# A change to a kernel

A Trainium2 kernel in raw Bass. Each change is traced through the code before it is run; then its result is given, and at the end why.

## The inputs

From the reference program:

~~~python
D_MODEL = 1024
BATCH = 1
SEQ = 1024
DEPTH = 1
N_Q_HEADS = 8
N_KV_HEADS = 2
HEAD_DIM = 64
WINDOW = 128
ATTN_BLOCK = WINDOW
ROPE_THETA = 10000.0
MLSTM_HEADS = 4
MLSTM_HEAD_DIM = 128
MLSTM_CHUNK = 64
CONV_WIDTH = 4
D_FF = -(-8 * D_MODEL // (3 * 256)) * 256
NORM_EPS = 1e-6
ATTN_Q_WIDTH = N_Q_HEADS * HEAD_DIM
ATTN_KV_WIDTH = N_KV_HEADS * HEAD_DIM
MLSTM_WIDTH = MLSTM_HEADS * MLSTM_HEAD_DIM
IN_SPLIT_SIZES = (ATTN_Q_WIDTH, ATTN_KV_WIDTH, ATTN_KV_WIDTH,
                  MLSTM_WIDTH, MLSTM_WIDTH, MLSTM_WIDTH, MLSTM_WIDTH,
                  MLSTM_HEADS, MLSTM_HEADS, D_MODEL, D_MODEL)
IN_WIDTH = sum(IN_SPLIT_SIZES)
RET_HEADS = 8
DSA_HEADS = 8
RET_WIDTH = RET_HEADS * HEAD_DIM
DSA_WIDTH = DSA_HEADS * HEAD_DIM
MIX_WIDTH = RET_WIDTH + DSA_WIDTH
IDX_HEADS = 8
IDX_DIM = 64
TOPK_MAX = 256
RET_CHUNK = 128
Q_BLOCK = 128
D_FF_2 = 2816
CONV_WIDTH_2 = 3
EPS = 1e-6
_drawn_inputs = setup_inputs
def setup_inputs(seed=0):
    out = dict(first_inputs(seed))
    for name, value in second_inputs(seed + 1).items():
        if name != "x":
            out[name + "_2"] = value
    return out
def setup_inputs(seed=0):
    import zlib
    import numpy as np
    out = dict(_drawn_inputs(seed))
    spreads = {}
    factors = {'conv_b': 8.0,
     'attn_sinks': 7.722,
     'mix_norm_post_2': 4.027,
     'ffn_norm_pre_2': 3.753,
     'ffn_norm_post_2': 5.511,
     'conv_b_2': 7.57}
    for name, (base, spread) in spreads.items():
        noise = np.random.default_rng([zlib.crc32(name.encode()), seed]).standard_normal(out[name].shape)
        drawn = base * np.exp(spread * noise) if base else spread * noise
        out[name] = __import__('jax').numpy.asarray(drawn.astype(out[name].dtype))
    for name, factor in factors.items():
        out[name] = (out[name] * factor).astype(out[name].dtype)
    return out
~~~

## The kernel

This version passes the check below. Parts that the changes do not touch are left out, as marked.

~~~python
import itertools
import numpy as np
from contextlib import ExitStack
import concourse.bass as bass
from concourse import mybir
F32 = mybir.dt.float32
R32 = mybir.dt.float32r
I32 = mybir.dt.int32
ALU = mybir.AluOpType
ACT = mybir.ActivationFunctionType
AX = mybir.AxisListType
P = 128
SEQ = 1024
D = 1024
TB = SEQ // P
KD = D // P
HALF = SEQ // 2
# ... lines 18 to 20 left out
MH, MD = 4, 128
FF = 2816
FT = FF // P
# ... lines 24 to 32 left out
    def __init__(self, eng, sem):
        self.eng, self.sem, self.base, self.k, self.i, self.per = eng, sem, 0, 0, None, 0
# ... lines 35 to 45 left out
        at = self.base + self.k
        self.eng.wait_ge(self.sem, at if self.i is None else self.i * self.per + at)
class Core:
    def __init__(self, nc, dram):
        self.nc, self.dram, self.n, self.sems, self.cursor = nc, dram, 0, [], 0
        self.base = -(-nc.sbuf_base // 64) * 64
# ... lines 52 to 55 left out
    def renew_sems(self):
        self.nc.clear_and_free_semaphores(self.sems)
        self.nc.all_engine_barrier()
        self.sems = []
    def lay(self, kb, name, shape, dt=F32):
        self.n += 1
        return self.nc.alloc_sbuf_tensor_at(f"sb_{name}_{self.n}", shape, dt, offset=self.base + int(kb * 1024))
    def sb(self, scope, name, shape, dt=F32):
        at = self.cursor
# ... lines 65 to 70 left out
    core.cursor = min(core.cursor, at)
class Pair:
    def __init__(self, hi, lo):
        self.hi, self.lo = hi, lo
# ... lines 75 to 77 left out
    def __init__(self, core, kb, name):
        self.parts = [Pair(core.lay(kb + 32 * n, f"{name}_hi{n}", [P, KD, HALF], R32), core.lay(kb + 32 * n + 16, f"{name}_lo{n}", [P, KD, HALF], R32))
                      for n in range(2)]
# ... lines 81 to 85 left out
    nc.tensor.matmul(out, stationary.hi, moving.hi, start=start, stop=False)
    nc.tensor.matmul(out, stationary.hi, moving.lo, start=False, stop=False)
    return nc.tensor.matmul(out, stationary.lo, moving.hi, start=False, stop=stop)
# ... lines 89 to 92 left out
def in_chunks(eng, round_, chain=None, per=0):
# ... lines 94 to 108 left out
        wv = dr["w_ada"].rearrange("a (k p) n -> p (a k) n", p=P)
# ... lines 110 to 112 left out
            def _(act):
                angles.sines(act)
                act.wait_ge(x_got, 16 * TB)
                for t in range(TB):
                    nc.scalar.activation(junk[:, :], x_sb[:, t, :], ACT.Square, scale=D ** -0.5, accum_out=ms[:, t:t + 1]).then_inc(squared, 1)
                    act.wait_ge(squared, t + 1)
            @block.sync
            def _(sp):
                for n in range(2 * KD):
                    if n == 8:
                        for t in range(TB):
                            sp.dma_start(x_sb[:, t, :], dr["x"][0, t * P:(t + 1) * P, :]).then_inc(x_got, 16)
                    if n >= 8:
                        sp.wait_ge(wa_used, n - 7)
                    sp.dma_start(wt[:, n % 8, :], wv[:, n % KD, n // KD * D:(n // KD + 1) * D]).then_inc(wa_got[n % 8], 16)
# ... lines 128 to 147 left out
            def _(pe):
                for j in range(2):
                    pe.wait_ge(acc_ready, j + 1)
                    for n in range(KD):
                        last = nc.tensor.matmul(core.ps[:, 0, j * KD + n:j * KD + n + 1],
                                                acc[:, j, n * P:(n + 1) * P], cst["ones"][:, 0:1], start=True, stop=True)
                    last.then_inc(summed, 1)
class LateMod:
    PARTS = 4
    def __init__(self, core, wt, acc, modc, cst, col, hf_gain, post):
        self.core, self.wt, self.acc, self.modc, self.cst, self.col = core, wt, acc, modc, cst, col
        self.hf_gain, self.post = hf_gain, post
        self.got = [core.sem(f"late_got{u}") for u in range(4)]
        self.used, self.ready, self.summed = (core.sem(n) for n in ("late_used", "late_ready", "late_summed"))
        self.wv = core.dram["w_ada"].rearrange("a (k p) n -> p (a k) n", p=P)
# ... lines 163 to 189 left out
        nc, modc, col = self.core.nc, self.modc, self.col
# ... lines 191 to 195 left out
def norm_phase(core, x_sb, h, gain, shift, cst, ms, load=None):
# ... lines 197 to 206 left out
            def _(sp):
                if load:
                    sp.dma_start(*load).then_inc(loaded, 16)
                    sp.wait_ge(loaded, 16)
            @block.gpsimd
            def _(pool):
                nc.gpsimd.tensor_scalar(rs[:, :], ms[:, :], EPS, 1.0, ALU.add, ALU.mult).then_inc(root, 1)
                pool.wait_ge(root, 1)
                nc.gpsimd.tensor_tensor(rs[:, :], rs[:, :], cst["minus_half"], ALU.pow).then_inc(root, 1)
                for n in range(2 * KD):
                    pool.wait_ge(val_ready, n + 1)
                    nc.gpsimd.tensor_scalar(h.half(n % KD, n // KD).hi, val[:, n % RING, :], 1.0, 0.0,
                                            ALU.mult, ALU.add).then_inc(hi_done, 1)
            @block.scalar
            def _(act):
                for n in range(2 * KD):
                    k = n % KD
                    act.wait_ge(turned, n + 1)
                    if n >= RING:
                        act.wait_ge(split_done, n - RING + 1)
                    nc.scalar.activation(val[:, n % RING, :], core.ps[:, n % 8, :], ACT.Identity, scale=gain[:, k:k + 1],
                                         bias=shift[:, k:k + 1] if shift is not None else 0.0).then_inc(val_ready, 1)
            @block.vector
            def _(dve):
                dve.wait_ge(root, 2)
                for t in range(TB):
                    nc.vector.tensor_scalar(x_sb[:, t, :], x_sb[:, t, :], rs[:, t:t + 1], None, ALU.mult).then_inc(y_ready, 1)
                for n in range(2 * KD):
                    part = h.half(n % KD, n // KD)
                    dve.wait_ge(val_ready, n + 1)
                    dve.wait_ge(hi_done, n + 1)
                    nc.vector.tensor_tensor(part.lo, val[:, n % RING, :], part.hi.bitcast(F32), ALU.subtract).then_inc(split_done, 1)
                dve.wait_ge(split_done, 2 * KD)
            @block.tensor
            def _(pe):
                for n in range(2 * KD):
                    k, hf = n % KD, n // KD
                    if n >= 8:
                        pe.wait_ge(val_ready, n - 7)
                    for t in range(4):
                        if k == 0:
                            pe.wait_ge(y_ready, hf * 4 + t + 1)
                        last = nc.tensor.transpose(core.ps[:, n % 8, t * P:(t + 1) * P],
                                                   x_sb[:, hf * 4 + t, k * P:(k + 1) * P], cst["ident"])
                    last.then_inc(turned, 1)
# ... lines 252 to 256 left out
        def _(sp):
            for dst, src in loads:
                sp.dma_start(dst, src).then_inc(got, 16)
            sp.wait_ge(got, 16 * len(loads))
        @block.vector
        def _(dve):
            if cst:
                nc.vector.memset(cst["ones"], 1.0).then_inc(set_, 1)
                dve.wait_ge(set_, 1)
class Angles:
    def __init__(self, core, scope, cst, pos, cos, sin, zeros):
        self.nc, self.cst, self.pos, self.cos, self.sin, self.zeros = core.nc, cst, pos, cos, sin, zeros
        self.posf = core.sb(scope, "posf", [P, TB])
        self.ang = core.sb(scope, "ang", [P, TB, HD // 2])
        self.turns = core.sb(scope, "turns", [P, 2, TB, HD // 2])
        self.rest = core.sb(scope, "rest", [P, 2, TB, HD // 2])
        self.reduced, self.waves = core.sem("reduced"), core.sem("waves")
# ... lines 274 to 278 left out
        for part in self.zeros:
# ... lines 280 to 284 left out
        for w, ahead in ((0, 0.25), (1, 0.0)):
# ... lines 286 to 302 left out
def rows_phase(core, h, wv, chunks, cos, sin, cst, late=None):
    nc = core.nc
    with ExitStack() as scope:
        raw = core.sb(scope, "w_raw", [P, KD, 512])
# ... lines 307 to 467 left out
L = P
LANES = (0, 32, 64, 96)
class Gates:
    def __init__(self, core, places, if_rows, b_i, b_f, cst, lane, b, gcol, dec, v_ones):
        self.core, self.nc, self.cst, self.if_rows, self.b_i, self.b_f = core, core.nc, cst, if_rows, b_i, b_f
        self.lane, self.b, self.gcol, self.dec, self.v_ones = lane, b, gcol, dec, v_ones
        self.i_row, self.f_row, self.a_row, self.logf, self.m = (
            core.lay(kb, n, [MH, SEQ]) for n, kb in zip(("i_row", "f_row", "abs_f", "logf", "m"), places))
        small = core.lay(places[5], "gate_small", [MH, 3 * TB])
        self.mprev, self.last_less, self.dec_row = (small[:, n * TB:(n + 1) * TB] for n in range(3))
        (self.turned, self.abs_ready, self.exp_out, self.ln_done, self.rows_ready, self.exp_done, self.g_turned) = (core.sem(n) for n in (
            "gates_turned", "abs_ready", "gate_exp", "ln_done", "gate_rows_ready", "gate_exps", "g_turned"))
        self.chunk = lambda a: a.rearrange("p (n l) -> p n l", l=L)
        self.each = lambda a: a.unsqueeze(2).to_broadcast([MH, TB, L])
# ... lines 482 to 528 left out
        for q, at in enumerate(LANES):
# ... lines 530 to 545 left out
def window_phase(core, at, h, wv, qT, kT, v, sink, yaT, taps, conv_bias, qkT, soT, gates_of, cst):
    nc, lay = core.nc, core.lay
    n_qk, n_o = 2 * MH, MH
    M, U = n_qk + n_o, 2 * TB
    raw = lay(at["raw"], "w_raw", [P, 2, KD, P])
# ... lines 551 to 555 left out
    small = lay(at["mask"] + 2, "small", [P, 6, 2, 4])
    mx, neg, sd, es, den, part = (small[:, n] for n in range(6))
# ... lines 558 to 563 left out
    ps = lambda j: core.ps[:, 2 * j:2 * j + 2, :].rearrange("p b n -> p (b n)")
# ... lines 565 to 567 left out
        def _(sp):
            for m in range(M + 1):
                if m >= 2:
                    sp.wait_ge(split_done, m - 1)
                sp.dma_start(raw[:, m % 2], wv[:, :, column(m):column(m) + P]).then_inc(w_got[m % 2], 16)
        @block.gpsimd
        def _(pool):
            for m in range(M + 1):
                pool.wait_ge(w_got[m % 2], 16 * (m // 2 + 1))
                if m >= 2:
                    pool.wait_ge(mm_done, 2 * m - 2)
                split_tile(nc, pool, passed, hi_done, m + 1, raw[:, m % 2], w[:, m % 2], split_done)
# ... lines 580 to 613 left out
                        last = nc.tensor.transpose(core.ps[:, 6 + c, j * P:(j + 1) * P], pr[:, u % 2, j, c * P:(c + 1) * P], cst["ident"])
# ... lines 615 to 627 left out
                    last = nc.tensor.transpose(core.ps[:, 7, j * P:(j + 1) * P], ob[:, 2 * j:2 * j + 2, :], cst["ident"])
# ... lines 629 to 759 left out
def recurrent_phase(core, at, h, wv, wba, wbm, qT, kT, v, R, gcol, dec, yaT, soT, w_norm, ya, ym, mT, spill, next_w, cst):
    nc, lay = core.nc, core.lay
    E, KB = MD + 1, MH
    STEPS, EVERY, M = 2 * KD * KD, 12, 2 * KD
    raw = lay(at["raw"], "gate_raw", [P, KD, P])
# ... lines 765 to 771 left out
    sq, small = lay(at["sq"], "square", [P, MH, MD]), lay(at["sq"] + 2, "head_sums", [P, 2, MH])
# ... lines 773 to 787 left out
    with nc.Block() as block:
# ... lines 789 to 887 left out
                    last = nc.tensor.transpose(core.ps[:, 4, hd * MD:(hd + 1) * MD], kT[:, hd, n * L:(n + 1) * L], cst["ident"])
# ... lines 889 to 915 left out
                    last = nc.tensor.transpose(core.ps[:, 2, hd * MD:(hd + 1) * MD], v[:, n, hd, 0:MD], cst["ident"])
# ... lines 917 to 946 left out
        def _(dve):
# ... lines 948 to 1000 left out
            def gated(n):
                dve.wait_ge(h_turned, n + 1)
                for hd in range(MH):
                    part = soT[:, hd, n * L:(n + 1) * L]
# ... lines 1005 to 1104 left out
class Up:
    CONV, UNITS = 2, 2
    def __init__(self, core, at, h, wg, wu, spill, late, next_w, conv=None):
        self.core, self.nc, self.h, self.sources, self.spill, self.late, self.conv = core, core.nc, h, (wg, wu), spill, late, conv
        base, more_at = at
        lay = core.lay
        self.y = lay(base + 96, "gate_up", [P, 2, 2, SEQ])
        self.raw = lay(base + 112, "w_raw", [P, 2, KD, P])
# ... lines 1113 to 1134 left out
        (self.pair_sum, self.pair_hi, self.pair_lo, self.m_done, self.copied, self.part, self.gate_done, self.conv_base, self.conv_taps, self.pool_pair) = (
            core.sem(n) for n in ("pair_sums", "pair_hi_done", "pair_lo_done", "m_done", "copied", "part", "gate_done", "conv_base", "conv_taps", "pool_pair"))
        self.pair_got, self.spilled = ([core.sem(f"{n}{j}") for j in range(2)] for n in ("pair_got", "act_spilled"))
        self.next_got, self.next_hi_done, self.next_done, self.ring_got, self.placed = (core.sem(n) for n in ("next_got", "next_hi_done", "next_done", "ring_got", "placed"))
        self.rounds = FT // 2 - self.CONV
# ... lines 1140 to 1150 left out
    def next_first(self):
        two = lambda a: a.rearrange("p (c n) -> p c n", c=2)
        return Pair(two(self.next.hi[:, :]), two(self.next.lo[:, :]))
    def in_rounds(self, eng, body):
# ... lines 1155 to 1160 stand in the diff
                lambda: h.half(4 + k, 0), lambda: h.half(k, 1))[p]()
    def block(self, s, row, col):
        return self.pairs_raw[:, s, 4 * col:4 * col + 4, row * P:(row + 1) * P]
    def factors(self, s, p):
        a = lambda row, col: self.block(s, row, col)
        return ((a(0, 0), a(1, 1), ALU.add), (a(1, 0), a(1, 1), ALU.add), (a(0, 0), a(0, 1), ALU.add), (a(1, 0), a(0, 0), ALU.subtract),
                (a(0, 1), a(1, 1), ALU.subtract), (a(1, 1), None, None), (a(0, 0), None, None))[p]
    def out_tile(self, s, row, half):
        return self.y[:, row, s, half * HALF:(half + 1) * HALF]
    def summed(self, n):
        h, k, kind = self.h, n % 4, n // 4
# ... lines 1172 to 1178 stand in the diff
                sp.dma_start(self.raw[:, s], src[:, :, 2 * P + j * P:3 * P + j * P]).then_inc(self.w_got[s], 16)
        def spill(tile_no, done, j):
            sp.wait_ge(self.act_done, done)
# ... lines 1182 to 1192 left out
        def at_end():
# ... lines 1194 to 1198 left out
            for k in range(4):
                sp.dma_start(self.ring[:, k, :], self.spill[:, k, 0:HALF]).then_inc(self.ring_got, 16)
# ... lines 1201 to 1208 left out
            for j in range(2):
                spill(bass.ds(i * 2 + (2 * self.CONV + j), 1), i * 2 + (2 * self.CONV + j + 1), j)
# ... lines 1211 to 1217 stand in the diff
        a, b, op = self.factors(s, p)
        src = a if op is None else self.tmp[:, (5 * s + p) % 2, :].rearrange("p (k c) -> p k c", c=P)
        self.nc.gpsimd.tensor_tensor(self.wp.lo[:, p], src, self.wp.hi[:, p].bitcast(F32), ALU.subtract).then_inc(self.pair_lo, 1)
# ... lines 1221 to 1229 left out
        nc.gpsimd.tensor_scalar(self.units[:, 0], closing.cst["ident"], 1.0, 0.0, ALU.mult, ALU.add)
        nc.gpsimd.tensor_scalar(self.units[:, 1], closing.cst["ident"], -1.0, 0.0, ALU.mult, ALU.add).then_inc(self.units_made, 1)
# ... lines 1232 to 1246 left out
        nc, core, h = self.nc, self.core, self.h
        def first(n, hf, turned=()):
# ... lines 1249 to 1307 left out
    def sum_high(self, act, n):
# ... lines 1309 to 1312 left out
        self.nc.scalar.activation(dest.hi, t, ACT.Copy).then_inc(self.sum_hi, 1)
    def high(self, act, i, s, p):
        a, b, op = self.factors(s, p)
        act.wait_ge(self.m_done, i * 14 + (7 * s + p + 1))
# ... lines 1317 to 1319 left out
        else:
            if p < self.by_dve:
                act.wait_ge(self.pair_sum, i * (2 * self.by_dve) + (self.by_dve * s + p + 1))
            else:
# ... lines 1324 to 1330 stand in the diff
            at = lambda row: slice(i * 2 + (row * 2 * FT + s * FT + j), i * 2 + (row * 2 * FT + s * FT + j) + 1)
            act.wait_ge(self.read, 2 * i + j + 1)
# ... lines 1333 to 1335 left out
            if i and not s:
                act.wait_ge(self.act_done, 2 * (i - 1) + j + 1)
            nc.scalar.activation(y[:, j, s], self.banks(j, s), ACT.Identity, scale=taps[:, at(2)], bias=bias[:, at(0)]).then_inc(self.base_done, 1)
# ... lines 1339 to 1357 left out
        for j, (first, end) in enumerate(self.shares()):
# ... lines 1359 to 1374 left out
        def one(i, last):
            for s in range(2):
# ... lines 1377 to 1389 left out
                act.wait_ge(self.part, i * 16 + (8 * s + 2))
# ... lines 1391 to 1395 left out
                free(0)
# ... lines 1397 to 1402 stand in the diff
                    if self.conv:
                        taps, bias = self.conv
                        at = lambda row: bass.ds(i * 2 + (row * 2 * FT + s * FT + 2 * self.CONV + j), 1)
                        if not s:
                            act.wait_ge(self.act_done, i * 2 + (2 * self.CONV - 1 + j))
                        nc.scalar.activation(self.z[:, j], y[:, j, s], ACT.Identity, scale=taps[:, at(2)], bias=bias[:, at(0)]).then_inc(self.conv_base, 1)
# ... lines 1409 to 1444 left out
    def dve(self, dve):
# ... lines 1446 to 1460 left out
        def old(i, j, before=lambda: None):
# ... lines 1462 to 1472 left out
            up = y[:, j, 1] if conv else self.banks(j, 1)
# ... lines 1474 to 1478 left out
        for j, (first, end) in enumerate(self.shares()):
# ... lines 1480 to 1488 left out
        def one(i, last):
            for s in range(2):
# ... lines 1491 to 1524 left out
                for j in range(2):
# ... lines 1526 to 1534 left out
                    if s:
# ... lines 1536 to 1538 left out
                        else:
                            dve.wait_ge(self.part, i * 16 + (16 + 7 + j))
                        up = self.z[:, j] if conv else y[:, j, 1]
                        if last:
                            nc.vector.tensor_tensor(self.ring[:, 4 + j, :], up[:, 0:HALF], y[:, j, 0, 0:HALF], ALU.mult).then_inc(self.placed, 1)
                            nc.vector.tensor_tensor(self.late[:, FT - 2 + j, :], up[:, HALF:], y[:, j, 0, HALF:], ALU.mult).then_inc(self.act_done, 1)
                        else:
                            nc.vector.tensor_tensor(y[:, j, 1], up, y[:, j, 0], ALU.mult).then_inc(self.act_done, 1)
        self.in_rounds(dve, one)
        dve.wait_ge(self.act_done, FT)
# ... lines 1549 to 1562 stand in the diff
        small = lay(at["small"] + 2, "sums", [P, 5 * TB])
        self.ssq = small[:, 0:2 * TB].rearrange("p (t c) -> p t c", c=2)
        self.rs, self.ms, self.rs2 = (small[:, n * TB:(n + 1) * TB] for n in (2, 3, 4))
        if h is not None:
            self.val = [[lay(kb + 2 * n, f"val{n}", [P, HALF]) for n in range(many)] for kb, many in ((at["val"], 2), (at["a"][0], len(late_banks)))]
        self.xin = [lay(kb, f"x_in{n}", [P, 4, D]) if kb is not None else mix[:, 0:4, :] for n, kb in enumerate(at["x"])]
# ... lines 1569 to 1571 left out
        self.stored = [core.sem(f"stored{n}") for n in range(2)]
# ... lines 1573 to 1604 left out
    def highs(self, u):
        return 2 * u - (1 if u and self.first else 0)
# ... lines 1607 to 1612 left out
    def split_high(self, act, u):
        nc = self.nc
        src, a, raw, w = self.parts(u)
        if u >= (3 if self.first else 2):
# ... lines 1617 to 1623 stand in the diff
            act.wait_ge(self.act_got[0][k % 4], 16 * (k // 4))
        nc.scalar.activation(a.hi, src, ACT.Copy).then_inc(self.split_hi, 1)
        if u == 0 and self.first:
# ... lines 1627 to 1636 stand in the diff
            pool.sem_inc(self.w_lo, 1)
            return
        pool.wait_ge(self.split_hi, self.highs(u) + 2)
        self.nc.gpsimd.tensor_tensor(w.lo, raw, w.hi.bitcast(F32), ALU.subtract).then_inc(self.w_lo, 1)
    def product(self, eng, i):
        if i in (7, 11, 15):
            eng.wait_ge(self.k_done, (i // 4) * self.kt)
        else:
            eng.wait_ge(self.prod_done, i + 1 - (i > 7) - (i > 11))
    def load_act(self, sp, k, hf):
        spill, dest = self.acts
        if not hf:
            sp.wait_ge(self.a_lo, k - 3)
        sp.dma_start(dest(k, hf), spill[:, k, hf * HALF:(hf + 1) * HALF]).then_inc(self.act_got[hf][k % 4], 16)
    def sp(self, sp, ahead=None):
        kt = self.kt
        for u in range(kt):
            self.load(sp, u)
            if self.acts and 4 <= u + 2 < kt - 2:
                self.load_act(sp, u + 2, 0)
            if self.acts and u % 2 == 0:
                self.load_act(sp, u // 2, 1)
            if u == 3:
                for t in range(4):
                    sp.dma_start(self.xin[0][:, t, :], self.x_dram[0, t * P:(t + 1) * P, :]).then_inc(self.x_got[t], 16)
            if ahead:
                ahead(u)
        for v in range(2 * kt):
            self.load(sp, kt + v)
            if self.acts and kt // 2 + v < kt - 2:
                self.load_act(sp, kt // 2 + v, 1)
            if v == (18 if self.x_in_rows else 4):
                sp.wait_ge(self.a_lo, kt)
                if self.x_in_rows:
                    sp.wait_ge(self.turned, KD)
                    sp.wait_ge(self.stored[0], 64)
                for t in range(4, TB):
                    sp.dma_start(self.xin[1][:, t - 4, :], self.x_dram[0, t * P:(t + 1) * P, :]).then_inc(self.x_got[t], 16)
# ... lines 1675 to 1678 left out
    def store(self, sp, half):
        for t in range(4 * half, 4 * half + 4):
            sp.wait_ge(self.x_done, t + 1)
            sp.dma_start(self.out_dram[0, t * P:(t + 1) * P, :], self.mix[:, t, :]).then_inc(self.stored[half], 16)
    def step(self, pe, u):
        first, many = (0, 8) if u < self.kt else (8 + (u - self.kt) // self.kt * 4, 4)
        self.products(pe, u, range(first, first + many)).then_inc(self.k_done, 1)
    def products(self, pe, u, places):
        kt, nc = self.kt, self.nc
        k, slot = self.at_step(u)
        pe.wait_ge(self.a_lo, u + 1)
        pe.wait_ge(self.w_lo, u + 1)
        stage = 0 if u < kt else 1 + (u - kt) // kt
        for i in places:
            t, c = self.place(i)
            if k == 0 and i == 6:
                pe.wait_ge(self.gg_ready, 1)
            if k == 0 and stage == 1:
# ... lines 1697 to 1702 stand in the diff
                done.then_inc(self.prod_done, 1)
        return done
    def pe(self, pe):
# ... lines 1706 to 1714 stand in the diff
            self.products(pe, u, range(6, 8)).then_inc(self.k_done, 1)
        for u in range(2, 3 * kt):
            self.step(pe, u)
            if 10 <= u - kt < 14 and self.h is not None:
                self.turn(pe, 2 * (u - kt - 10))
                self.turn(pe, 2 * (u - kt - 10) + 1)
# ... lines 1721 to 1732 left out
    def take(self, dve, i):
        t, c = self.place(i)
        self.product(dve, i)
        part = slice(c * HALF, (c + 1) * HALF)
# ... lines 1737 to 1743 left out
    def scale_row(self, dve, t):
        dve.wait_ge(self.rooted, t // 4 + 1)
        dve.wait_ge(self.stored[t // 4], 64)
        self.nc.vector.tensor_scalar(self.mix[:, t, :], self.mix[:, t, :], self.rs2[:, t:t + 1], None, ALU.mult).then_inc(self.y_ready, 1)
    def scale_row_late(self, act, t):
        act.wait_ge(self.rooted, 2)
        act.wait_ge(self.stored[1], 64)
        self.nc.scalar.activation(self.mix[:, t, :], self.mix[:, t, :], ACT.Copy, scale=self.rs2[:, t:t + 1]).then_inc(self.y_ready, 1)
    def value(self, n):
        return self.val[n // KD][n % KD % len(self.val[n // KD])][:, :]
    def low(self, dve, n):
        part = self.h.half(n % KD, n // KD)
        dve.wait_ge(self.val_ready, n + 1)
        dve.wait_ge(self.hi_made, n + 1)
# ... lines 1758 to 1772 stand in the diff
                self.split_a(dve, kt + v + 2)
            if v == -1:
# ... lines 1775 to 1806 left out
    def new_square(self, act, t):
        act.wait_ge(self.x_done, t + 1)
        act.wait_ge(self.squared, self.new_square_no(t) - 1)
        self.nc.scalar.activation(self.junk[:, :], self.mix[:, t, :], ACT.Square, scale=D ** -0.5,
                                  accum_out=self.ms[:, t:t + 1]).then_inc(self.squared, 1)
    def shape(self, act, n):
        k, ring = n % KD, len(self.val[n // KD])
        act.wait_ge(self.turned, n + 1)
        if k >= ring:
# ... lines 1816 to 1824 stand in the diff
                self.split_high(act, kt + v + 2)
            if v == -1:
# ... lines 1827 to 1855 left out
        nc, at = self.nc, slice(4 * half, 4 * half + 4)
# ... lines 1857 to 1862 left out
    def pool(self, pool, ahead=None):
# ... lines 1864 to 1869 stand in the diff
        for v in range(-2, 2 * kt):
# ... lines 1871 to 1882 left out
    def pool_tail(self, pool):
# ... lines 1884 to 1890 stand in the diff
            def ahead(u):
                if u in (1, 2, 4, 6):
# ... lines 1893 to 1913 stand in the diff
                if u in (1, 3, 5, 7):
                    up.split_first(pool, u // 2)
            pool.sem_inc(up.split_done, 2)
# ... lines 1917 to 1943 stand in the diff
    kt = closing.kt
    early = COS = 2 * TB * HD
    raw = [lay(base + 4 + 2 * n, f"iq_raw{n}", [P, W]) for n in range(3)]
# ... lines 1947 to 1973 left out
    with nc.Block() as block:
        @block.sync
        def _(sp):
            def ahead(u):
                v = u - kt
                if v == 16:
                    sp.wait_ge(closing.a_lo, kt)
                    sp.dma_start(tables[:, 0:COS], tables_dram[:, 0:COS]).then_inc(tables_got, 16)
                if v in range(18, 34, 2):
                    k = (v - 18) // 2
                    if k >= 3:
                        sp.wait_ge(wi_lo, k - 2)
                    sp.dma_start(raw[k % 3][:, :], wv[:, k, OFF_IQ:OFF_IK]).then_inc(raw_got[k % 3], 16)
# ... lines 1987 to 2032 left out
                        last = nc.tensor.transpose(core.ps[:, at, j * P:(j + 1) * P], rs[:, t % 2, j * P:(j + 1) * P], cst["ident"])
# ... lines 2034 to 2036 left out
                        last = nc.tensor.transpose(core.ps[:, at, q * P:(q + 1) * P], q_rows[:, 4 * a + q, :, :].bitcast(F32), cst["ident"])
# ... lines 2038 to 2113 left out
        def _(dve):
            chain = Chain(dve, own)
            def ahead(u):
                if u - kt in range(20, 36, 2):
                    k = (u - kt - 20) // 2
                    dve.wait_ge(wi_hi, k + 1)
                    nc.vector.tensor_tensor(wi.lo[:, k, :], raw[k % 3][:, :], wi.hi[:, k, :].bitcast(F32), ALU.subtract).then_inc(wi_lo, 1)
            def rope(n):
# ... lines 2122 to 2125 left out
                lo = sin[:, t:t + 1, 0:HD // 2].to_broadcast([P, heads, HD // 2])
# ... lines 2127 to 2154 left out
            def add_up(n):
                t, q = units[n]
                part = bias[:, AT[t]:AT[t] + SPAN[t]]
# ... lines 2158 to 2203 left out
        def _(act):
            def ahead(u):
                if u - kt in range(20, 36, 2):
                    k = (u - kt - 20) // 2
                    act.wait_ge(raw_got[k % 3], 16 * (k // 3 + 1))
                    nc.scalar.activation(wi.hi[:, k, :], raw[k % 3][:, :], ACT.Copy).then_inc(wi_hi, 1)
# ... lines 2210 to 2300 left out
SPAN = [(t + 1) * P for t in range(TB)]
AT = [sum(SPAN[:t]) for t in range(TB)]
# ... lines 2303 to 2309 left out
class TopK:
    def __init__(self, core, scope, bias, tops):
        self.core, self.nc, self.bias, self.tops = core, core.nc, bias, tops
        self.cand, self.later, self.fell = (core.sb(scope, n, [P, NP_], I32) for n in ("cand", "later", "fell"))
        self.sign, self.cnt, self.need = (core.sb(scope, n, [P, NP_]) for n in ("sign", "cnt", "need"))
        at = core.cursor
        self.masks = core.sb(scope, "masks", [P, sum(SPAN[t] for t in PICKED)], mybir.dt.bfloat16)
        self.eq, self.cum = (core.lay(at / 1024 + 4 * n, name, [P, SEQ]) for n, name in enumerate(("eq", "cum")))
        self.gt = core.sb(scope, "gt", [P, SEQ], mybir.dt.bfloat16)
        self.masked, self.counted, self.above, self.summed, self.chosen, self.joined, self.marked, self.signed, self.cut = (core.sem(n) for n in (
            "masked", "counted", "above", "summed", "chosen", "joined", "marked", "signed", "cut"))
# ... lines 2321 to 2346 left out
        nc, at, cols = self.nc, self.value(self.cand), slice(group.start, group.stop)
# ... lines 2348 to 2382 left out
        self.nc.scalar.activation(self.span(self.gt, j), self.span(self.gt, j), ACT.Copy, accum_out=self.cnt[:, j:j + 1]).then_inc(self.summed, 1)
# ... lines 2384 to 2397 left out
class Retention:
    def __init__(self, core, scope, mixT, qT, v_d, k_d, kr, vr, gr, sw, cst):
        self.core, self.nc, self.cst, self.mixT, self.qT = core, core.nc, cst, mixT, qT
# ... lines 2401 to 2423 left out
            last = self.nc.tensor.transpose(self.core.ps[:, 3, j * P:(j + 1) * P], self.kr[:, r % 2, j * P:(j + 1) * P], self.cst["ident"])
# ... lines 2425 to 2434 left out
        nc, ps, vr = self.nc, self.core.ps, self.heads(self.vr[:, r % 2, :])
# ... lines 2436 to 2454 left out
            last = self.nc.tensor.transpose(self.core.ps[:, 3, j * P:(j + 1) * P], self.gr[r % 3][:, j * P:(j + 1) * P], self.cst["ident"])
# ... lines 2456 to 2476 left out
        src = self.core.ps[:, 3, :].rearrange("p (j c) -> p j c", c=P)
        return self.nc.scalar.activation(self.kc[:, :, :], src, ACT.Copy)
    def outputs_out(self, r):
        src = self.core.ps[:, 3, :].rearrange("p (j c) -> p j c", c=P)
# ... lines 2481 to 2513 left out
class Sparse:
    def __init__(self, core, at, small_at, q_tiles, k_parts, av, bias, attT, cst, marked):
        lay = core.lay
        self.core, self.nc, self.q_tiles, self.k_parts, self.av, self.bias, self.attT, self.cst = core, core.nc, q_tiles, k_parts, av, bias, attT, cst
        self.sc, self.pr = lay(at, "scores", [P, 2, SEQ]), lay(at + 8, "probs", [P, 2, SEQ])
        self.pT, self.ob = lay(at + 16, "probs_T", [P, 2, TB, P]), lay(at + 24, "out_rows", [P, 4, RH, HD])
        small = lay(small_at, "sparse_small", [P, 4 + 2 * RH])
# ... lines 2521 to 2537 left out
        for at in range(0, SPAN[t], HALF):
# ... lines 2539 to 2634 left out
def spread_phase(core, h, wv, cos, sin, cst, bias, retention_of, spill, q_rows, q_tiles, tops, sparse_of, first_w, next_w, next_raw, next_first):
# ... lines 2636 to 2640 left out
    with ExitStack() as scope:
# ... lines 2642 to 2683 left out
        with nc.Block() as block:
# ... lines 2685 to 2856 left out
            def _(dve):
# ... lines 2858 to 2860 left out
                def rope(n):
# ... lines 2862 to 2869 left out
                    lo = sin[:, t:t + 1, 0:HD // 2].to_broadcast([P, RH, HD // 2])
# ... lines 2871 to 2967 left out
            def _(act):
                def highs(c, first, last):
                    for k in range(first, last):
                        n = c * KD + k
                        act.wait_ge(raw_got[n % 4], 16 * (n // 4 + n % 4 // 2))
                        if c:
                            act.wait_ge(k_used, (c - 1) * KD + k + 1)
                        nc.scalar.activation(w.hi[:, k, :], raw[:, n % 4, :], ACT.Copy).then_inc(hi_done, 1)
# ... lines 2976 to 3072 left out
def block_kernel(nc, dram, out, const_names, ret_names):
    tile_of = lambda w: w.rearrange("a (k p) n -> p (a k) n", p=P)
# ... lines 3075 to 3077 left out
    H, FREE, X = 7.5, 7.5 + 64, 7.5 + 160
    with ExitStack() as ctx:
# ... lines 3080 to 3084 left out
        stream = [nc.dram_tensor(f"stream{n}", [1, SEQ, D], F32, kind="Internal").ap() for n in range(3)]
# ... lines 3086 to 3095 left out
        col = by_name.__getitem__
# ... lines 3097 to 3131 left out
        recurrent_phase(core, dict(raw=FREE + 98, w=w_tiles, wb_raw=FREE + 32.5, wb=FREE + 52.5, sg=(FREE + 62, FREE + 134.25), work=FREE + 122, sq=FREE + 52.5),
# ... lines 3133 to 3135 left out
                        nc.dram_tensor("gates_kept", [2 * KD, P, HALF], F32, kind="Internal").ap(), tile_of(dram["w_out"])[:, 0, :], cst)
        two = lambda a: a.rearrange("p k c -> p (k c)").rearrange("p (c n) -> p c n", c=2)
        core.renew_sems()
        act_kept = nc.dram_tensor("act_kept", [FT, P, SEQ], F32, kind="Internal").ap().rearrange("k p n -> p k n")
# ... lines 3140 to 3143 left out
        up = Up(core, (FREE, FREE + 16), h, tile_of(dram["w_ffn_gate"]), tile_of(dram["w_ffn_up"]), act_kept, act_late,
# ... lines 3145 to 3169 left out
        spill = [nc.dram_tensor(f"spill{n}", [1, SEQ, RH * HD], F32, kind="Internal").ap() for n in range(2)]
# ... lines 3171 to 3175 left out
        next_first = Pair(lay(FREE + 81.5, "next_hi", [P, 2, HALF], R32), lay(FREE + 85.5, "next_lo", [P, 2, HALF], R32))
# ... lines 3177 to 3180 left out
        core.renew_sems()
        closing = Closing(core, dict(raw=H + 32, w=H + 40, gain=H + 56, small=H + 60, a=(FREE + 58.5, FREE + 66.5), val=FREE + 90.5, x=(H, FREE + 2.5)),
                          lambda k, hf: retT[:, hf, k, :] if k < 4 else attT[:, k - 4, hf * HALF:(hf + 1) * HALF], KD,
                          tile_of(dram["w_out_2"]), col("mix_norm_post_2"), lay(FREE + 26.5, "rows_mid2", [P, TB, D]),
                          stream[1], stream[2], cst, h, col("ffn_norm_pre_2"), None, first=next_first[:, :])
# ... lines 3186 to 3197 stand in the diff
    import numpy as np
    p = np.arange(128)
    rows = p[:, None]
    small = [("ident", np.eye(128)),
# ... lines 3202 to 3223 left out
def kernel(**inputs):
# ... lines 3225 to 3239 left out
    dram = {n: nc.dram_tensor(f"in_{n}", a.shape, _mybir.dt.from_np(a.dtype), kind="ExternalInput").ap() for n, a in arrays.items()}
# ... lines 3241 to 3244 left out
~~~

## The check

Each version is built for the chip and then run in the instruction-level simulator with its race detector on. The run must end, and the outputs must be finite and agree with the reference within bounds. A version can fail by a data race, a semaphore race, a deadlock, NaN or inf, wrong values, a read of memory that it has not written, or a refusal by the build. The simulator fills memory that was never written with NaN and refuses most reads of bytes that still belong to an earlier tile.

## Change 1, to the kernel above

~~~diff
--- before.py
+++ after.py
@@ -1155,6 +1155,13 @@
         with eng.Fori(0, self.rounds - 1) as i:
             body(i, False)
         body(self.rounds - 1, True)
+    def product_no(self, p):
+        return 14 * self.rounds + p + 1
+    def wait_bank(self, pe, b):
+        if b == 0:
+            pe.wait_ge(self.copied, 6 * self.rounds + 1)
+        elif b < 7:
+            pe.wait_ge(self.part, 16 * self.rounds + (1, 2, 3, 4, 6, 8)[b - 1])
     def moving(self, p, k):
         h = self.h
         return (lambda: self.sums[0][:, k], lambda: h.half(k, 0), lambda: h.half(4 + k, 1), lambda: self.sums[1][:, k], lambda: self.sums[2][:, k],
@@ -1172,7 +1179,7 @@
         a, b, op = ((h.half(k, 0), h.half(4 + k, 1), ALU.add), (h.half(k, 0), h.half(k, 1), ALU.add), (h.half(4 + k, 0), h.half(4 + k, 1), ALU.add),
                     (h.half(k, 1), h.half(4 + k, 1), ALU.subtract), (h.half(4 + k, 0), h.half(k, 0), ALU.subtract))[kind]
         return a, b, op, (self.sums[kind][:, k] if kind < 3 else a)
-    def sp(self, sp):
+    def sp(self, sp, followed=False):
         for j in range(2):
             for s, src in enumerate(self.sources):
                 sp.wait_ge(self.split_done, 4 + 2 * j + s + 1)
@@ -1211,7 +1218,8 @@
         self.in_rounds(sp, one)
         for j in range(2):
             sp.wait_ge(self.spilled[j], 16 * (self.rounds - 1 + self.CONV))
-        sp.wait_ge(self.ring_got, 64)
+        if not followed:
+            sp.wait_ge(self.ring_got, 64)
     def low(self, pool, i, s, p):
         at = i * 14 + (7 * s + p + 1)
         pool.wait_ge(self.pair_hi, at)
@@ -1324,7 +1332,7 @@
                 act.wait_ge(self.pool_pair, i * 4 + (2 * s + p - 2))
             src = self.tmp[:, (5 * s + p) % 2, :].rearrange("p (k c) -> p k c", c=P)
         self.nc.scalar.activation(self.wp.hi[:, p], src, ACT.Copy).then_inc(self.pair_hi, 1)
-    def act(self, act):
+    def act(self, act, ahead=None):
         nc, y = self.nc, self.y
         def base(i, j, s):
             taps, bias = self.conv
@@ -1397,6 +1405,8 @@
                 copy_out(2, self.out_tile(s, 0, 1), 2)
                 for p in range(2, 7):
                     make(p)
+                if ahead and last and s:
+                    ahead()
                 for j in range(2):
                     if self.conv or not s:
                         act.wait_ge(self.part, i * 16 + (8 * s + 8 + 7 + j))
@@ -1549,14 +1559,14 @@
         dve.wait_ge(self.placed, 2)
 class Closing:
     BANKS = [0, 1, 2, 3, 4, 5, 6, 7, 0, 1, 2, 3, 6, 7, 1, 3]
-    def __init__(self, core, at, tile, kt, wv, gain, mix, x_dram, out_dram, cst, h=None, h_gain=None, h_shift=None, late_banks=(5, 7, 1, 3), first=None, acts=None):
+    def __init__(self, core, at, tile, kt, wv, gain, mix, x_dram, out_dram, cst, h=None, h_gain=None, h_shift=None, late_banks=(5, 7, 1, 3), first=None, acts=None, up=None, diag=None):
         self.core, self.nc, self.tile, self.kt, self.wv, self.gain, self.mix = core, core.nc, tile, kt, wv, gain, mix
         self.x_dram, self.out_dram, self.cst, self.h, self.h_gain, self.h_shift = x_dram, out_dram, cst, h, h_gain, h_shift
         lay = core.lay
         self.raw = lay(at["raw"], "out_raw", [P, 4, HALF])
         self.w = Pair(lay(at["w"], "out_hi", [P, 4, HALF], R32), lay(at["w"] + 8, "out_lo", [P, 4, HALF], R32))
         self.a = Pair(lay(at["a"][0], "a_hi", [P, 4, HALF], R32), lay(at["a"][1], "a_lo", [P, 4, HALF], R32))
-        self.late_banks, self.first, self.acts = late_banks, first, acts
+        self.late_banks, self.first, self.acts, self.up, self.diag = late_banks, first, acts, up, diag if up else mix[:, 0, :]
         self.act_got = [[core.sem(f"act_got{hf}_{n}") for n in range(4)] for hf in range(2)]
         self.gg = lay(at["gain"], "gain_rows", [P, D])
         self.junk = lay(at["small"], "junk", [P, D], mybir.dt.bfloat16)
@@ -1617,7 +1627,10 @@
             act.wait_ge(self.k_done, self.slot_used(u))
         k = self.at_step(u)[0]
         if k >= self.kt - 2:
-            pass
+            if self.up and u < self.kt:
+                act.wait_ge(self.up.placed, k - self.kt + 3)
+            elif self.up:
+                act.wait_ge(self.up.act_done, k + 1)
         elif self.acts and u >= self.kt:
             act.wait_ge(self.act_got[1][k % 4], 16 * (k // 4 + 1))
         elif self.acts and k >= 4:
@@ -1627,10 +1640,10 @@
             return
         act.wait_ge(self.w_got[self.at_step(u)[1]], self.got(u))
         nc.scalar.activation(w.hi, raw, ACT.Copy).then_inc(self.split_hi, 1)
-    def split_a(self, dve, u):
+    def split_a(self, eng, u):
         src, a, raw, w = self.parts(u)
-        dve.wait_ge(self.split_hi, self.highs(u) + 1)
-        self.nc.vector.tensor_tensor(a.lo, src, a.hi.bitcast(F32), ALU.subtract).then_inc(self.a_lo, 1)
+        eng.wait_ge(self.split_hi, self.highs(u) + 1)
+        (self.nc.gpsimd if self.up and u < 3 else self.nc.vector).tensor_tensor(a.lo, src, a.hi.bitcast(F32), ALU.subtract).then_inc(self.a_lo, 1)
     def split_w(self, pool, u):
         src, a, raw, w = self.parts(u)
         if u == 0 and self.first:
@@ -1697,6 +1710,8 @@
                 pe.wait_ge(self.squared, self.square_no(i - 8))
             if k == 0 and stage == 2:
                 pe.wait_ge(self.squared, self.square_no((6, 7, 9, 11)[i - 12]))
+            if self.up and u == 0 and i < 6:
+                self.up.wait_bank(pe, self.BANKS[i])
             w = self.first[:, c] if u == 0 and self.first else self.w[:, slot + (0 if stage else c)]
             done = multiply(nc, self.core.ps[:, self.BANKS[i], :], self.a[:, self.a_slot(u), t % 4 * P:(t % 4 + 1) * P], w, k == 0, k == kt - 1)
             if k == kt - 1 and i not in (7, 11, 15):
@@ -1706,9 +1721,11 @@
         kt, nc = self.kt, self.nc
         self.products(pe, 0, range(6))
         pe.wait_ge(self.diag_ready, KD)
+        if self.up:
+            self.up.wait_bank(pe, 6)
         for k in range(KD):
             last = nc.tensor.matmul(self.core.ps[:, 6 + k // 4, k % 4 * P:(k % 4 + 1) * P], self.cst["ones"],
-                                    self.mix[:, 0, k * P:(k + 1) * P], start=True, stop=True)
+                                    self.diag[:, k * P:(k + 1) * P], start=True, stop=True)
         last.then_inc(self.gg_done, 1)
         self.products(pe, 1, range(6))
         for u in (0, 1):
@@ -1758,15 +1775,18 @@
         self.nc.vector.tensor_tensor(part.lo, self.value(n), part.hi.bitcast(F32), ALU.subtract).then_inc(self.lo_made, 1)
     def dve(self, dve, ahead=None):
         kt, nc = self.kt, self.nc
-        self.split_a(dve, 0)
-        for k in range(KD):
-            nc.vector.tensor_scalar(self.mix[:, 0, k * P:(k + 1) * P], self.cst["ident"], self.gain[:, k:k + 1], None,
-                                    ALU.mult).then_inc(self.diag_ready, 1)
-        self.split_a(dve, 1)
-        dve.wait_ge(self.gg_done, 1)
-        nc.vector.tensor_copy(self.gg[:, :], self.core.ps[:, 6:8, :].rearrange("p b n -> p (b n)")).then_inc(self.gg_ready, 1)
+        if not self.up:
+            self.split_a(dve, 0)
+            for k in range(KD):
+                nc.vector.tensor_scalar(self.diag[:, k * P:(k + 1) * P], self.cst["ident"], self.gain[:, k:k + 1], None,
+                                        ALU.mult).then_inc(self.diag_ready, 1)
+            self.split_a(dve, 1)
+            dve.wait_ge(self.gg_done, 1)
+            nc.vector.tensor_copy(self.gg[:, :], self.core.ps[:, 6:8, :].rearrange("p b n -> p (b n)")).then_inc(self.gg_ready, 1)
+        else:
+            dve.wait_ge(self.a_lo, 3)
         dve.wait_ge(self.gg_ready, 1)
-        for u in range(2, kt):
+        for u in range(3 if self.up else 2, kt):
             self.split_a(dve, u)
         for v in range(-2, 2 * kt):
             if v + 2 < 2 * kt:
@@ -1816,9 +1836,22 @@
             act.wait_ge(self.lo_made, n - ring + 1)
         self.nc.scalar.activation(self.value(n), self.core.ps[:, self.turn_bank(n), :], ACT.Identity, scale=self.h_gain[:, k:k + 1],
                                   bias=self.h_shift[:, k:k + 1] if self.h_shift is not None else 0.0).then_inc(self.val_ready, 1)
+    def act_ahead(self, act):
+        up, nc = self.up, self.nc
+        act.wait_ge(up.ring_got, 64)
+        act.wait_ge(up.m_done, up.product_no(3))
+        self.split_high(act, 0)
+        for k in range(KD):
+            nc.scalar.activation(self.diag[:, k * P:(k + 1) * P], self.cst["ident"], ACT.Copy, scale=self.gain[:, k:k + 1]).then_inc(self.diag_ready, 1)
+        act.wait_ge(up.m_done, up.product_no(5))
+        self.split_high(act, 1)
     def act(self, act, ahead=None):
         kt = self.kt
-        for u in range(kt):
+        if self.up:
+            act.wait_ge(self.up.m_done, self.up.product_no(6))
+            act.wait_ge(self.gg_done, 1)
+            self.nc.scalar.activation(self.gg[:, :], self.core.ps[:, 6:8, :].rearrange("p b n -> p (b n)"), ACT.Copy).then_inc(self.gg_ready, 1)
+        for u in range(2 if self.up else 0, kt):
             self.split_high(act, u)
         for v in range(-2, 2 * kt):
             if v + 2 < 2 * kt:
@@ -1864,6 +1897,8 @@
         kt = self.kt
         chain = Chain(pool, self.summed)
         for u in range(kt):
+            if self.up and u < 3:
+                self.split_a(pool, u)
             self.split_w(pool, u)
             if ahead:
                 ahead(u)
@@ -1884,7 +1919,7 @@
         self.last_roots()
         for n in range(KD, 2 * KD):
             self.high(pool, n)
-def close_and_up(core, closing, up):
+def close_and_up(core, closing, up, last=None):
     with core.nc.Block() as block:
         @block.sync
         def _(sp):
@@ -1893,21 +1928,36 @@
                     up.load_first(sp, (1, 2, 4, 6).index(u))
             closing.sp(sp, ahead)
             closing.store(sp, 1)
-            up.sp(sp)
+            up.sp(sp, bool(last))
+            if last:
+                sp.wait_ge(up.m_done, up.product_no(3))
+                last.sp(sp)
+                last.store(sp, 1)
+                sp.wait_ge(last.stored[0], 64)
+                sp.wait_ge(last.stored[1], 64)
         @block.tensor
         def _(pe):
             closing.pe(pe)
             up.pe(pe, closing)
+            if last:
+                last.pe(pe)
         @block.vector
         def _(dve):
             closing.dve(dve)
             closing.dve_tail(dve)
             up.dve(dve)
+            if last:
+                last.dve(dve)
+                dve.wait_ge(last.x_done, TB)
         @block.scalar
         def _(act):
             closing.act(act)
             closing.act_tail(act)
-            up.act(act)
+            if last:
+                up.act(act, lambda: last.act_ahead(act))
+                last.act(act)
+            else:
+                up.act(act)
         @block.gpsimd
         def _(pool):
             def ahead(u):
@@ -1917,27 +1967,8 @@
             closing.pool(pool, ahead)
             closing.pool_tail(pool)
             up.pool(pool, closing)
-def close_last(core, closing):
-    with core.nc.Block() as block:
-        @block.sync
-        def _(sp):
-            closing.sp(sp)
-            closing.store(sp, 1)
-            sp.wait_ge(closing.stored[0], 64)
-            sp.wait_ge(closing.stored[1], 64)
-        @block.tensor
-        def _(pe):
-            closing.pe(pe)
-        @block.vector
-        def _(dve):
-            closing.dve(dve)
-            dve.wait_ge(closing.x_done, TB)
-        @block.scalar
-        def _(act):
-            closing.act(act)
-        @block.gpsimd
-        def _(pool):
-            closing.pool(pool)
+            if last:
+                last.pool(pool)
 def scores_phase(core, closing, h, wv, base, tables, tables_dram, cos, sin, cst, k_hi, k_lo, av, iw, bias, first_raw, first_w):
     nc, lay = core.nc, core.lay
     W, WS = 512, 2 * HD + HD + RH
@@ -3186,12 +3217,12 @@
         w_up = tile_of(dram["w_up_2"])
         up = Up(core, (FREE, FREE + 74.5), h, w_up[:, :, 0:FF], w_up[:, :, FF:2 * FF], act_kept, act_late,
                 tile_of(dram["w_down_2"])[:, 0, :], (col("conv_w_2"), col("conv_b_2")))
-        close_and_up(core, closing, up)
-        core.renew_sems()
         act2 = act_of(up)
-        close_last(core, Closing(core, dict(raw=H, w=H + 8, gain=H + 24, small=H + 28, a=(FREE + 88, FREE + 96), x=(H + 32, H + 48)),
-                                 act2, FT, tile_of(dram["w_down_2"]), col("ffn_norm_post_2"),
-                                 lay(FREE + 104, "rows_end", [P, TB, D]), stream[2], out, cst, first=up.next_first(), acts=(act_kept, act2)))
+        last = Closing(core, dict(raw=H, w=H + 8, gain=H + 24, small=H + 28, a=(FREE + 36, FREE + 28), x=(H + 32, H + 48)),
+                       act2, FT, tile_of(dram["w_down_2"]), col("ffn_norm_post_2"),
+                       lay(FREE + 104, "rows_end", [P, TB, D]), stream[2], out, cst, first=up.next_first(), acts=(act_kept, act2), up=up,
+                       diag=lay(H + 40, "gain_diagonal", [P, D]))
+        close_and_up(core, closing, up, last)
 _WEIGHTS = ["w_ada", "w_in", "w_branch_attn", "w_branch_mlstm", "w_out", "w_ffn_gate", "w_ffn_up", "w_ffn_down",
             "w_in_2", "w_out_2", "w_up_2", "w_down_2"]
 def shape_constants():
~~~

### Trace

1. Hunks in order.
- `product_no(p)` = 14*rounds+p+1 on `m_done`; `wait_bank` on `copied` and `part` for banks 0 to 6.
- `Up.sp` gains `followed`, which drops the final `ring_got` wait.
- `Up.act` gains `ahead`, called in the last round at s=1 after `make(2..6)`.
- `Closing` gains `up` and `diag`.
- `split_high` waits on `placed` or `act_done` for the two newest k. `split_a` runs on gpsimd for u<3.
- PE waits for banks before step 0 and before the diagonal; the diagonal is read from `diag`.
- `dve` drops splits 0 to 2, the diagonal and the gain copy. `act_ahead` and `act` take over the diagonal and the copy.
- `close_and_up` runs `last` in the same block; `close_last` and a `renew_sems` go.
- Operands of `last` move: `a=(FREE+36, FREE+28)`, `diag` at H+40; raw, w, gain, small and x keep H, H+8, H+24, H+28, (H+32, H+48).

2. Is `product_no` the right number? `high` waits for `i * 14 + (7 * s + p + 1)` before making tile (i,s,p), which is the previous use of slot p. For i=rounds-1, s=1 that is 14*rounds-7+p+1. The last use is seven products later, 14*rounds+p+1. It matches.

3. Do the early waits hold a deadlock? `ahead()` stands after `make(2..6)`, so every weight high part that PE needs from the scalar queue has been issued. Products 3 and 5 then need nothing that scalar issues later. `ring_got` needs sync's `at_end`, whose head is left out; the printed ring loads read tiles 0 to 3, stored early. PE's `copied` target 6*rounds+1 is met by scalar copies issued before `ahead`. No printed cycle appears.

4. The gain chain: scalar increments `diag_ready` eight times, PE waits for KD=8 and writes banks 6 and 7, increments `gg_done`, and scalar copies and increments `gg_ready`. DVE waits for `a_lo` 3 and `gg_ready` 1 before its own splits. Pool's three increments of `a_lo` come first, then DVE's, with a wait between, so the two incrementing engines are ordered. GpSimd `split_a` touches only SBUF, and the PSUM copy is on ScalarE, which the Trainium skill (PSUM) allows while barring GpSimd. This closes.

5. Which h bytes die when? The split-tensor constructor lays half n at kb+32n (hi) and +16 (lo). With h on the 64 KiB from H to FREE, `half(k,0).hi` is H+2k, and `half(k,1).hi` is H+32+2k, for k in 0..7. The `moving` table gives p=1 half(0..3,0), p=2 half(4..7,1), p=3 and p=4 sums, p=5 half(4..7,0), and p=6 `h.half(k, 1)` with k 0..3, that is H+32 to H+40.

6. Raw at H..H+8: read last by p=1; sync waits for `product_no(3)`. Closed. w.hi at H+8..16: read last by p=5; `split_high(1)` follows `product_no(5)`. Closed. w.lo at H+16..24: p=1. Closed. gg at H+24..28: p=5; its copy waits for `product_no(6)`. Closed. diag at H+40..44: half(4..5,1).hi, read last by p=2; written after `product_no(3)`. Closed.

7. Now x_in0, [P,4,1024] fp32, 16 KiB at H+32..48. Sync fills it at `if u == 3:`. It covers H+32..40, which product 6 still reads, and H+40..44, which is `diag` (row t=2). What holds sync back? Before `last.sp` only `product_no(3)`. Then at u=2 `load_act(sp, 4, 0)` waits for `a_lo` >= 1; at u=3 `load_act(sp, 5, 0)` waits for `a_lo` >= 2. The body of `load` is left out. Raw has four half slots and stage 0 uses two per step, so reuse at u=3 needs step 1's slots free, which is `w_lo` >= 2.

8. Does `a_lo` 2 or `w_lo` 2 imply product 6 or `gg_done`? Pool runs `split_a(0)`, `split_w(0)`, `split_a(1)`, `split_w(1)`. The last waits for `split_hi` >= highs(1)+2 = 3. Those three high parts come from `split_high(0)` and `split_high(1)`, both in `act_ahead`, whose strongest wait is `product_no(5)`. Neither `product_no(6)` nor `gg_done` stands before them; both stand in `last.act`, before `split_high(2)`. A value of 3 would cover both, but 2 does not.

9. So the x loads can be issued after product 5 with product 6 still reading H+32..40. They can also be issued before PE has read `diag`: PE does `products(0, range(6))`, six outputs with three matmuls each, then `wait_bank(6)`, and only then the eight diagonal matmuls. Meanwhile the row t=2 DMA writes H+40..44. Nothing printed orders these. The old version kept `diag` in `mix[:, 0]` and had the end of a block before this phase, so both overlaps are new. A hidden wait in `load` of `k_done` or of `w_lo` 3 would cover them; raw reuse alone does not call for either.

10. Remaining places. x_in1 is loaded at v=4 or later behind `a_lo` >= kt, far past product 6. a.hi and a.lo at FREE+28..44 overlay Up's area, whose layout is left out; slots 1 and 2 of a.hi wait for products 3 and 5, but the exact overlap cannot be formed. `stream[2]` is read after `stored` was waited for by `scale_row` and the late rows, which feed h and so `m_done`. `ring_got` is now waited for by scalar, and sync's next ring writes follow `a_lo` >= 1. These close as far as printed.

11. Forecast: the riskiest access is the x_in0 DMA at u=3, unordered with product 6's read of `half(k,1)` and with the diagonal matmuls' read of `diag`. A race detector should meet it as a data race. The doubt left is the body of `load`, which could carry a stronger wait.

Verdict before the run: it fails with a data race (chance of passing: 36 in 100).

### Result

The version failed with a data race.

~~~text
RaceCondition: Single-core race (core 0)
WRITE(sb_x_in0_688_19138) without proper synchronization with prior op READ(sb_h_hi1_14_62) which is PE instruction #11675, but this WRITE is only synchronized with PE instructions through #11672. The current op is SDMA packets on HWDGE queue of SP (qSPDynamicHW) engines 0,1,2,3,4,5,6,7,8,9,10,11,12,13,14,15 (#558 on engine 0).
Prior Instruction I-20976 :  PE Matmult out=[dt.float32@psum_set+3072:[[4096, 128], [1, 512]]] in=[dt.float32r@sb_h_hi1_14_62_set:[[4096, 128], [1, 512]], dt.float32r@sb_pair_lo_627_19123_set+3072:[[3584, 128], [1, 128]]] start_tensor_calc=False stop_tensor_calc=False tile_size=(128, 128) tile_position=(0, 0) 
Current Instruction I-19308 :  SP DMACopy out=[dt.float32@sb_x_in0_688_19138_set:[[4096, 128], [1, 1024]]] in=[dt.float32@stream2_set:[[1024, 128], [1, 1024]]] queue=qSPDynamicHW mode=Copy oob_is_err=True cce_op=AluOpType.bypass single_packet=False ant_dge_precooked=True  update:S[x_got0_694]+=16
~~~

## Trying a fix

Steps 8 and 9 found it: I-19308 is the x_in0 row t=0 load, and PE #11675 is product 6's third matmul, k=0, reading `half(0, 1).hi`. Synchronization through #11672 ends at product 5. The loads need `gg_done`, which also covers `diag` under row t=2.

~~~diff
--- before.py
+++ after.py
@@ -1671,4 +1671,6 @@
                 self.load_act(sp, u // 2, 1)
             if u == 3:
+                if self.up:
+                    sp.wait_ge(self.gg_done, 1)
                 for t in range(4):
                     sp.dma_start(self.xin[0][:, t, :], self.x_dram[0, t * P:(t + 1) * P, :]).then_inc(self.x_got[t], 16)
~~~

PE increments `gg_done` after product 6 and the eight diagonal matmuls, so one wait orders all four rows. Steps 0 and 1 have their loads issued by then, and the diagonal needs nothing later from sync, so no printed cycle appears. The other closings have `up` None and keep their order. The remaining risk is a later overlap of `a` or the ring with left-out parts of Up that this race hid; passing is likely. Chance of passing: 84 in 100.

The patched version passed the check.

The pass confirms that `gg_done` orders the x_in0 loads after product 6; the patched version was not run on a chip. The patch is a cure. Sync issues nothing later until the diagonal matmuls end. Not all four rows need `gg_done`: rows t=0 and t=1 need only the end of product 6, row t=2 needs the diagonal matmuls' end, and row t=3, over bytes last read by product 2, did not need the wait. That #11672 ends product 5 rests on the left-out `up.pe`. No run named the `diag` overlap alone.

## Why change 1 failed

The deciding rule, from the Trainium skill (architecture), is that engines run in parallel and synchronize only through semaphores, so the x loads need a chain from PE's last read of the bytes they overwrite. Before the change, `close_last` ran in a block of its own after `renew_sems`, with its barrier, which kept x_in0 off h. A chip could be harmed too: x bytes could replace h while PE streams it (not run).

The trace in hindsight. Step 8 decided it, and its count holds: highs(1)+2 = 1+2 = 3, reached with nothing stronger than `product_no(5)`.

Step 5 rested on h's place at H, which is left out; the message's pair of tensors supports it. Steps 7 and 9 left the body of `load` open, and the result shows no wait there that covers product 6. Step 3 on `copied` and step 10 on Up's area and the ring also rest on left-out lines.

Step 9's second overlap, row t=2 over `diag`, is unnamed by the message; the patched version lacks it, since `gg_done` follows the diagonal reads.

To carry over. When a phase is merged into the block before it, take every buffer laid over memory that the old phase still uses and find, for the first write of each part of it, by a DMA or by an engine, what orders it after the last access to those bytes; a chain ending one product earlier is not enough.
